# A change to a kernel

A Trainium2 kernel in raw Bass. Each change is traced through the code before it is run; then its result is given, and at the end why.

## The inputs

From the reference program:

~~~python
D_MODEL = 1024
BATCH = 1
SEQ = 1024
DEPTH = 1
NORM_EPS = 1e-6
GLA_HEADS = 4
GLA_DK = 64
GLA_DV = 128
GLA_GATE_RANK = 16
GLA_GATE_TEMP = 16.0
GLA_CHUNK = 64
GLA_KW = GLA_HEADS * GLA_DK
GLA_VW = GLA_HEADS * GLA_DV
HGRN_HEADS = 4
HGRN_DIM = 128
HGRN_CHUNK = 64
HGRN_W = HGRN_HEADS * HGRN_DIM
SSM_D_INNER = D_MODEL
SSM_HEAD_DIM = 64
SSM_HEADS = SSM_D_INNER // SSM_HEAD_DIM
SSM_GROUPS = 4
SSM_STATE = 128
SSM_CONV = 4
SSM_CHUNK = 128
SSM_CONV_DIM = SSM_D_INNER + 2 * SSM_GROUPS * SSM_STATE
N_BRANCHES = 3
MOE_GROUPS = 4
MOE_EXPERTS_PER_GROUP = 8
MOE_EXPERTS = MOE_GROUPS * MOE_EXPERTS_PER_GROUP
MOE_TOP_K = 2
MOE_FF = 512
MOE_BLOCK = 128
IN_SPLITS = (GLA_KW, GLA_KW, GLA_VW, GLA_GATE_RANK, GLA_VW,
             HGRN_W, HGRN_W, HGRN_W, HGRN_W,
             SSM_D_INNER, SSM_CONV_DIM, SSM_HEADS,
             N_BRANCHES * D_MODEL)
kernel_name = "hybrid_gla_hgrn2_ssd_hmoe"
~~~

The reference program's inputs, by name, type and shape:

~~~text
x: float32 [1, 1024, 1024]
norm1_w: float32 [1, 1024]
w_in: float32 [1, 1024, 9760]
gla_gk_up: float32 [1, 16, 256]
gla_gk_bias: float32 [1, 256]
gla_norm_w: float32 [1, 512]
hgrn_lb_logits: float32 [1, 512]
hgrn_norm_w: float32 [1, 512]
ssm_conv_w: float32 [1, 4, 2048]
ssm_conv_b: float32 [1, 2048]
ssm_dt_bias: float32 [1, 16]
ssm_a_log: float32 [1, 16]
ssm_d: float32 [1, 16]
ssm_norm_w: float32 [1, 1024]
w_br_gla: float32 [1, 512, 1024]
w_br_hgrn: float32 [1, 512, 1024]
w_br_ssm: float32 [1, 1024, 1024]
w_out: float32 [1, 1024, 1024]
norm2_w: float32 [1, 1024]
router_group_w: float32 [1, 1024, 4]
router_group_b: float32 [1, 4]
router_expert_w: float32 [1, 1024, 32]
router_expert_b: float32 [1, 32]
moe_w_gate: float32 [1, 32, 1024, 512]
moe_w_up: float32 [1, 32, 1024, 512]
moe_w_down: float32 [1, 32, 512, 1024]
final_norm_w: float32 [1024]
~~~

## The kernel

This version passes the check below. Parts that the changes do not touch are left out, as marked.

~~~python
import math
from contextlib import ExitStack
import numpy as np
import concourse.bass as bass
from concourse import mybir
F32 = mybir.dt.float32
F32R = mybir.dt.float32r
I32 = mybir.dt.int32
U32 = mybir.dt.uint32
U8 = mybir.dt.uint8
ALU = mybir.AluOpType
ACT = mybir.ActivationFunctionType
AX = mybir.AxisListType
P = 128
T = 1024
D = 1024
CH = 128
NCH = T // CH
KT = D // P
# ... lines 20 to 23 left out
SSM_HEADS, SSM_HD, SSM_GROUPS, SSM_STATE, SSM_CONV = 16, 64, 4, 128, 4
N_GROUPS, PER_GROUP = 4, 8
N_EXPERTS, FF = 32, 512
SLAB = 128
# ... lines 28 to 37 left out
def semaphores(nc, ctx, older=()):
    made = list(older)
    def clear():
        numbers = sorted(s.num for s in made)
        first = [n for n in numbers if n - 1 not in numbers]
        last = [n for n in numbers if n + 1 not in numbers]
        for a, z in zip(first, last):
            nc.gpsimd.sem_clear(range(a, z + 1))
        nc.all_engine_barrier()
    ctx.callback(clear)
    def sem(name):
        made.append(ctx.enter_context(nc.semaphore(name)))
        return made[-1]
    return sem
# ... lines 52 to 55 left out
        self.eng, self.sem, self.base, self.n = eng, sem, 0, 0
# ... lines 57 to 65 left out
def norm1_and_decays(nc, io, dr, ident, h_hi, h_lo, w_raw, w_hi, w_lo, x_n, qk_stored):
# ... lines 67 to 73 left out
    with ExitStack() as ctx:
        sb = lambda name, shape, dt=F32: ctx.enter_context(nc.sbuf_tensor(name, shape, dt))
        sem = semaphores(nc, ctx)
        h_f = [sb(f"h_f{b}", [P, KT, CH]) for b in range(2)]
        v_raw = sb("va_raw", [P, KT, P])
        v_hi = sb("va_hi", [P, KT, P], F32R)
        v_lo = sb("va_lo", [P, KT, P], F32R)
# ... lines 81 to 98 left out
        acc = [ctx.enter_context(nc.psum_tensor(f"acc{b}", [P, T], F32)) for b in range(3)]
        tr = ctx.enter_context(nc.psum_tensor("tr", [P, T], F32))
# ... lines 101 to 108 left out
        hf_ready = sem("hf_ready")
        hi_ready = sem("hi_ready")
# ... lines 111 to 114 left out
        v_split = sem("v_split")
# ... lines 116 to 133 left out
        v_hi_ready = sem("v_hi_ready")
        w_hi_ready = sem("w_hi_ready")
        dve_own = sem("dve_own")
# ... lines 137 to 142 stand in the diff
        def _(sp):
            def weights(i):
                if i >= 2:
                    sp.wait_ge(w_split, i - 1)
                sp.dma_start(w_raw[i % 2][:], io["w_in"][:, PAIRS[i]:PAIRS[i] + PAIR]
                             .rearrange("(k p) n -> p k n", p=P)).then_inc(w_loaded[i % 2], 16)
# ... lines 149 to 183 left out
        def _(pool):
# ... lines 185 to 188 left out
            nc.gpsimd.memset(v_raw[:], 0.0).then_inc(v_zero, 1)
# ... lines 190 to 192 left out
            def upper_part(c):
                pool.wait_ge(hf_ready, c + 1)
                nc.gpsimd.tensor_copy(h_hi[:, :, c * CH:(c + 1) * CH], h_f[c % 2][:]).then_inc(hi_ready, 1)
            def upper_w(i):
# ... lines 197 to 200 left out
                nc.gpsimd.tensor_copy(w_hi[b][:], w_raw[b][:]).then_inc(w_hi_ready, 1)
            pool.wait_ge(v_loaded, 32)
            nc.gpsimd.tensor_copy(v_hi[:], v_raw[:]).then_inc(v_hi_ready, 1)
# ... lines 204 to 213 stand in the diff
                pool.wait_ge(w_hi_ready, i + 1)
                nc.gpsimd.tensor_tensor(w_lo[i % 2][:], w_raw[i % 2][:], w_hi[i % 2][:].bitcast(F32), ALU.subtract).then_inc(w_split, 1)
        @block.scalar
        def _(act):
            own = Chain(act, act_own)
            for c in range(1, NX, 2):
# ... lines 220 to 226 stand in the diff
                own.link(nc.scalar.activation(x_n[c % 2][:], x_in[c % NX][:], ACT.Square, accum_out=stat[:, c, 0:1]))
                own.link(nc.scalar.activation(stat[:, c, 0:1], stat[:, c, 0:1], ACT.Ln, scale=1.0 / D, bias=cst[:, 0:1]))
                own.link(nc.scalar.activation(stat[:, c, 1:2], stat[:, c, 0:1], ACT.Exp, scale=-0.5))
                nc.scalar.activation(x_n[c % 2][:], x_in[c % NX][:], ACT.Copy, scale=stat[:, c, 1:2]).then_inc(xn_ready, 1)
# ... lines 231 to 250 left out
            for g in range(QK_T):
# ... lines 252 to 257 left out
                act.dma_start(dr["qk"][g * P:(g + 1) * P, :], x_n[g % 2][:]).then_inc(qk_stored[g % 2], 16)
        @block.vector
        def _(dve):
# ... lines 261 to 263 left out
            def rest(c):
                dve.wait_ge(hi_ready, c + 1)
                nc.vector.tensor_tensor(h_lo[:, :, c * CH:(c + 1) * CH], h_f[c % 2][:],
                                        h_hi[:, :, c * CH:(c + 1) * CH].bitcast(F32), ALU.subtract).then_inc(h_ready, 1)
            def turned(c):
# ... lines 269 to 275 stand in the diff
                nc.vector.tensor_tensor(w_lo[i][:], w_raw[i][:], w_hi[i][:].bitcast(F32), ALU.subtract).then_inc(w_split, 1)
            dve.wait_ge(par_in, 16 * N_PAR)
# ... lines 278 to 292 stand in the diff
            rest_w(1)
            turned(6)
            rest(6)
            turned(7)
# ... lines 297 to 328 left out
            for q in range(N_CHAIN):
# ... lines 330 to 344 left out
                if q <= HF_T:
                    if q >= 3:
                        dve.wait_ge(keys_stored[b], 16 * ((q - 1) // 2))
                    nc.vector.tensor_tensor(keys[b][:], ld[b][:], xs[b][:], ALU.subtract).then_inc(karg_ready, 1)
# ... lines 349 to 352 left out
        @block.tensor
# ... lines 354 to 366 stand in the diff
                    if half == 0 and (q, k) in TURNS:
                        turn(TURNS[q, k])
                    for w, h in ((hi, h_hi), (hi, h_lo), (lo, h_hi)):
                        ins = nc.tensor.matmul(acc[q][:, hs], w[:, k, :], h[:, k, hs], start=k == 0 and w is hi and h is h_hi,
# ... lines 371 to 373 left out
            def tile(q, hi, lo):
                for k in range(KT):
                    for w, h in ((hi, h_hi), (hi, h_lo), (lo, h_hi)):
                        for half in range(2):
                            hs = slice(half * 512, half * 512 + 512)
                            ins = nc.tensor.matmul(acc[q % 3][:, hs], w[:, k, :], h[:, k, hs],
                                                   start=k == 0 and w is hi and h is h_hi,
# ... lines 381 to 387 stand in the diff
                for q in range(FIRST):
                    if half == 0 and q < 2:
                        pe.wait_ge((v_split, w_split)[q], 1)
                    ws = slice((q - 1) * P, q * P)
# ... lines 392 to 413 left out
def project(nc, io, dr, h_hi, h_lo, w_raw, w_hi, w_lo, l_raw, l_hi, l_lo, qk_stored, stored):
    HEAD = [(FIRST_PAIR, "silu", dr["silu_a"][0:PAIR]), (FIRST_PAIR + PAIR, "silu", dr["silu_a"][PAIR:2 * PAIR])]
    LOOPS = [(COL["hq"], 2, "silu", dr["silu_a"][512:1024]),
# ... lines 417 to 423 left out
    with ExitStack() as ctx:
        sb = lambda name, shape, dt=F32: ctx.enter_context(nc.sbuf_tensor(name, shape, dt))
        sem = semaphores(nc, ctx, qk_stored)
# ... lines 427 to 430 left out
        ps = [ctx.enter_context(nc.psum_tensor(f"ps{b}", [P, 2 * T], F32)) for b in range(2)]
        w_loaded = [sem(f"w_loaded{b}") for b in range(2)]
        taps_loaded = [sem(f"taps_loaded{b}") for b in range(2)]
        hi_ready = sem("hi_ready")
# ... lines 435 to 444 left out
        block = ctx.enter_context(nc.Block())
# ... lines 446 to 577 left out
def mixers(nc, io, dr, ident, h_hi, h_lo, l_raw, l_hi, l_lo, stored):
# ... lines 579 to 584 left out
    NH = GLA_HEADS + HG_HEADS
# ... lines 586 to 589 left out
    with ExitStack() as ctx:
        sb = lambda name, shape, dt=F32: ctx.enter_context(nc.sbuf_tensor(name, shape, dt))
        sem = semaphores(nc, ctx, stored)
# ... lines 593 to 598 left out
        tok = sb("b_dt", [P, NCH, 2, SSM_HEADS])
# ... lines 600 to 612 left out
        l_out = many(2, "l_out", [P, 512])
# ... lines 614 to 620 left out
        psum = ctx.enter_context(nc.psum_tensor("psum", [P, 8, 512], F32))
# ... lines 622 to 625 left out
        ya, yb = y_out[:, 0:NH, :], y_out[:, NH:2 * NH, :]
# ... lines 627 to 651 left out
        l_stored = [sem(f"l_stored{b}") for b in range(2)]
# ... lines 653 to 671 left out
        ya_stored = sem("ya_stored")
        yb_stored = sem("yb_stored")
# ... lines 674 to 699 left out
        block = ctx.enter_context(nc.Block())
        turns = lambda c: c // 2 + 1
        def project_stored(eng):
            for b in range(2):
                eng.wait_ge(stored[b], 16 * PROJECT_STORES)
        @block.sync
# ... lines 706 to 711 stand in the diff
                b = c % 2
# ... lines 713 to 759 left out
            for c in range(NCH):
                n = c + 1
                if n < NCH:
# ... lines 763 to 770 left out
                    sp.wait_ge(yt_ready, c + 1)
# ... lines 772 to 778 stand in the diff
                    sp.wait_ge(state_ready, c + 1)
# ... lines 780 to 786 stand in the diff
        def _(pool):
# ... lines 788 to 812 left out
        def _(act):
# ... lines 814 to 818 left out
            def late_hi(t):
                act.wait_ge(l_loaded[t % 2], 16 * (t // 2))
                act.wait_ge(l_done, 2 * (t - 2) + 2)
                nc.scalar.copy(l_hi[t % 2][:], l_raw[t % 2][:]).then_inc(l_hi_ready, 1)
            def late(h):
                t = h // 2
                act.wait_ge(l_done, h + 1)
                if h >= 2:
# ... lines 827 to 834 stand in the diff
                    late_load(t + 3)
# ... lines 836 to 841 left out
            def gla_hgrn_scale(c):
                act.wait_ge(ms_ready, c + 1)
                nc.scalar.activation(flat(ya), mid_ps, ACT.Ln, bias=eps[:]).then_inc(ms_read, 1)
                act.wait_ge(ms_read, c + 1)
                nc.scalar.activation(ya, ya, ACT.Exp, scale=-0.5).then_inc(rs_ready, 1)
            def ssm_squares(c):
                act.wait_ge(yt_ready, c + 1)
                if c:
                    act.wait_ge(yb_stored, 16 * c)
# ... lines 851 to 1295 left out
GU, DN = 4, 2
GK, DK = 2 * KT // GU, FF // P // DN
KEPT = 5
AHEAD = 2
def piece(io, e, p):
    return io["moe"][e, p].rearrange("p (k f) -> p k f", k=GK if p < GU else DK)
def merge_and_route(nc, io, dr, ident, w_raw, y_raw, recs, recs_in):
    HT = T // 2
    HC = NCH // 2
    YK = 16
    BRANCH = ((0, 4), (4, 8), (8, 16))
    DM = D // P
    PIECES, PK = 8, 2
    WP = KT // 2
    OUT0 = (3, 0, 1, 2)
    BATCHES = ((0, 4), (4, 2), (6, 1), (7, 1))
    NL = N_GROUPS + N_EXPERTS
    BIG = 3e38
    N_PAR = 6
# ... lines 1315 to 1320 stand in the diff
        sb = lambda name, shape, dt=F32: ctx.enter_context(nc.sbuf_tensor(name, shape, dt))
        sem = semaphores(nc, ctx)
        y_hi, y_lo = sb("y_hi", [P, YK, HT], F32R), sb("y_lo", [P, YK, HT], F32R)
        w_hi = [sb(f"wb_hi{b}", [P, 2048], F32R) for b in range(2)]
        w_lo = [sb(f"wb_lo{b}", [P, 2048], F32R) for b in range(2)]
        gate = [sb(f"gate{b}", [P, 3, HT]) for b in range(2)]
# ... lines 1327 to 1339 left out
        tok = sb("tok", [P, NCH])
        nth = sb("nth", [P, 1])
        upper, ones = sb("upper", [P, P]), sb("ones", [P, P])
        ml, oh1, oh2, tmp = (sb(n, [P, HC, N_EXPERTS]) for n in ("ml", "oh1", "oh2", "tmp"))
        oh, ohp = (sb(n, [P, NCH, N_EXPERTS]) for n in ("oh", "ohp"))
        gmax, gsum, gidx, m1, m2, i1, i2, e2, w1, w2, r1, r2 = (sb(f"rt_{n}", [P, HC]) for n in range(12))
        gt, gs = sb("gt", [P, HC, N_GROUPS]), sb("gs", [P, HC, N_GROUPS])
        slot = sb("slot", [P, 2, NCH], U32)
        rec = sb("rec", [P, 2, NCH, 4], U32)
        cnt = sb("cnt", [P, N_EXPERTS])
        work, work_i = sb("work_f", [P, 2]), sb("work_i", [P, 2], I32)
        psum = ctx.enter_context(nc.psum_tensor("mpsum", [P, 8, 512], F32))
# ... lines 1352 to 1354 left out
        turn_ps = lambda c, a: psum[:, 6 if c < HC or a == 0 else 5, :]
        lg_ps, rank_ps, cnt_ps = psum[:, 7, 0:NL], psum[:, 4, 0:NCH * N_EXPERTS], psum[:, 0, 0:N_EXPERTS]
        y_part = lambda p: (xh[p - 4][:].rearrange("p (k t) -> p k t", k=PK) if 4 <= p < PIECES
# ... lines 1358 to 1364 left out
        y_flat = lambda b: y_raw[b][:].rearrange("p k f -> p (k f)")
        squared = lambda c: y_flat(c // 2)[:, c % 2 * D:c % 2 * D + D] if c < HC else spare[1][:, 512:512 + D]
        w_loaded = [sem(f"w_loaded{b}") for b in range(2)]
        w_hi_ready = sem("w_hi_ready")
        w_ready = sem("w_ready")
        w0_loaded, w0_hi_ready, w0_ready = sem("w0_loaded"), sem("w0_hi_ready"), sem("w0_ready")
        y_first = [sem(f"y_first{b}") for b in range(PIECES)]
        y_second = [sem(f"y_second{b}") for b in range(4)]
        y_hi_ready = sem("y_hi_ready")
        y_ready = sem("y_ready")
        y_free = sem("y_free")
        gate_loaded = [sem(f"gate_loaded{b}") for b in range(2)]
# ... lines 1377 to 1403 left out
        rank_ready = sem("rank_ready")
        total_ready = sem("total_ready")
        cnt_ready = sem("cnt_ready")
        rec_ready = sem("rec_ready")
        scattered = sem("scattered")
        work_ready = sem("work_ready")
        work_stored = sem("work_stored")
# ... lines 1411 to 1423 stand in the diff
        w0_raw = w_raw[0][:].rearrange("p k n -> p (k n)")
        @block.sync
        def _(sp):
            def weights(s):
                if s >= 2:
                    sp.wait_ge(w_ready, s - 1)
                src = io["w_br"][s % (DM + WP)] if s % (DM + WP) < DM else io["w_o"][s % (DM + WP) - DM]
                sp.dma_start(w_raw[s % 2][:].rearrange("p k n -> p (k n)"), src).then_inc(w_loaded[s % 2], 16)
            def gates(n):
# ... lines 1433 to 1440 stand in the diff
                    sp.wait_ge(h2_ready, HC)
                    sp.wait_ge(hT_ready, 2 * HC)
                sp.dma_start(xh[c % HC][:], io["x"][c * CH:(c + 1) * CH, :]).then_inc(x_loaded, 16)
            def x2_out(c, nth_ready):
                sp.wait_ge(x2_ready, nth_ready + 1)
                sp.dma_start(dr["x2"][c * CH:(c + 1) * CH, :], xh[c % HC][:]).then_inc(x2_stored[c % HC], 16)
# ... lines 1447 to 1492 left out
            for p in range(WP):
                weights(2 * DM + WP + p)
                if p < AHEAD:
# ... lines 1496 to 1498 left out
                    sp.dma_start(y_raw[p][:], piece(io, 0, p)).then_inc(pieces_in, 16)
            for p in range(DN):
                sp.wait_ge(w_ready, 2 * (DM + WP) - 1 + p)
                sp.dma_start(w_raw[p][:], piece(io, 0, GU + p)).then_inc(pieces_in, 16)
            x2_out(HC, HC)
            for c in range(HC + 1, NCH):
# ... lines 1505 to 1515 stand in the diff
                sp.wait_ge(h2_stored[b], 32)
        @block.gpsimd
        def _(pool):
            nc.gpsimd.memset(h2T[:].rearrange("p k t -> p (k t)").bitcast(U32), EMPTY).then_inc(empty_ready, 1)
            nc.gpsimd.iota(it32[:], pattern=[[1, N_EXPERTS]], base=0, channel_multiplier=0, allow_small_or_imprecise_dtypes=True).then_inc(const_ready, 1)
            nc.gpsimd.iota(itg[:], pattern=[[1, N_GROUPS]], base=0, channel_multiplier=0, allow_small_or_imprecise_dtypes=True).then_inc(const_ready, 1)
            nc.gpsimd.iota(grp[:], pattern=[[1, N_GROUPS], [0, PER_GROUP]], base=0, channel_multiplier=0, allow_small_or_imprecise_dtypes=True).then_inc(const_ready, 1)
            nc.gpsimd.iota(tok[:], pattern=[[CH, NCH]], base=0, channel_multiplier=1, allow_small_or_imprecise_dtypes=True).then_inc(const_ready, 1)
# ... lines 1524 to 1526 left out
            nc.gpsimd.memset(rec[:], 0).then_inc(const_ready, 1)
# ... lines 1528 to 1534 left out
            def scatter(i):
                c0, n = BATCHES[i]
# ... lines 1537 to 1550 left out
        def _(act):
# ... lines 1552 to 1597 left out
            def turned(i, c):
                for a in range(2):
                    act.wait_ge(hT_ready, 2 * i + a + 1)
                    if i:
                        act.wait_ge(lg_ready, i)
                    else:
                        act.wait_ge(filled, 16)
                    nc.scalar.copy(h2T[:, 4 * a:4 * a + 4, :].rearrange("p k t -> p (k t)"), turn_ps(c, a)).then_inc(hT_sb, 1)
# ... lines 1606 to 1630 left out
            for i, c in enumerate(OUT0):
                squares(c, i)
            upper_w(DM + WP + 1)
            rstd(0, HC, HC)
# ... lines 1635 to 1642 stand in the diff
            upper_w(2 * (DM + WP) - 2)
            upper_w(2 * (DM + WP) - 1)
# ... lines 1645 to 1651 left out
        def _(dve):
# ... lines 1653 to 1655 left out
            def rest_w(s):
                dve.wait_ge(w_hi_ready, s + 1)
                if s < 2 * DM + WP:
                    hi, lo = w_hi[s % 2][:], w_lo[s % 2][:]
                else:
                    p = s - 2 * DM - WP
                    hi, lo = (t[:].rearrange("p k t -> p (k t)")[:, p * 2048:(p + 1) * 2048] for t in (y_hi, y_lo))
                tt(lo, w_raw[s % 2][:].rearrange("p k n -> p (k n)"), hi.bitcast(F32), ALU.subtract).then_inc(w_ready, 1)
# ... lines 1664 to 1668 left out
            def gated(n):
                dve.wait_ge(gate_ready, n + 1)
                dve.wait_ge(mm_done, steps_done(step_of(n)))
                g, ps, d = gate[n % 2], br_ps(n), n % DM
                tt(g[:, 0:2, :], ps[:, 0:2, :], g[:, 0:2, :], ALU.mult)
                L(tt(g[:, 2, :], ps[:, 2, :], g[:, 2, :], ALU.mult))
                L(tt(g[:, 0, :], g[:, 0, :], g[:, 1, :], ALU.add))
                L(tt(g[:, 0, :], g[:, 0, :], g[:, 2, :], ALU.add))
                L(nc.vector.tensor_copy(m_hi[:, d, :], g[:, 0, :]))
                tt(m_lo[:, d, :], g[:, 0, :], m_hi[:, d, :].bitcast(F32), ALU.subtract).then_inc(merged_ready, 1)
            def x2(c, done):
# ... lines 1680 to 1689 left out
            def logits_in(i, c):
                dve.wait_ge(rstd_ready, 1 if c < HC else c - HC + 2)
                dve.wait_ge(lg_ready, i + 1)
                stt(lg[:, c, :], lg_ps, stat[:, 1, c:c + 1], rb[:], ALU.mult, ALU.add).then_inc(lg_in, 1)
# ... lines 1694 to 1703 left out
            def pick_group(i):
                c0, n = BATCHES[i]
                dve.wait_ge(lg_in, c0 + n)
                g4, e32 = lg[:, c0:c0 + n, 0:N_GROUPS], lg[:, c0:c0 + n, N_GROUPS:NL]
                L(red(gmax[:, 0:n], g4, ALU.max))
                tt(gt[:, 0:n, :], g4, b4(gmax, n), ALU.subtract).then_inc(gate_arg, 1)
                first_max(gidx, g4, gmax, itg, n, N_GROUPS, gs[:, 0:n, :])
                L(tt(tmp[:, 0:n, :], row(grp, n, N_EXPERTS), b32(gidx, n), ALU.is_equal))
                L(tt(ml[:, 0:n, :], e32, tmp[:, 0:n, :], ALU.mult))
                L(ts(tmp[:, 0:n, :], tmp[:, 0:n, :], BIG, -BIG, ALU.mult, ALU.add))
                L(tt(ml[:, 0:n, :], ml[:, 0:n, :], tmp[:, 0:n, :], ALU.add))
                L(red(m1[:, 0:n], ml[:, 0:n, :], ALU.max))
            def pick_first(i):
                n = BATCHES[i][1]
                first_max(i1, ml[:, 0:n, :], m1, it32, n, N_EXPERTS, tmp[:, 0:n, :])
                L(tt(oh1[:, 0:n, :], row(it32, n, N_EXPERTS), b32(i1, n), ALU.is_equal))
                L(ts(tmp[:, 0:n, :], oh1[:, 0:n, :], -BIG, None, ALU.mult))
                L(tt(ml[:, 0:n, :], ml[:, 0:n, :], tmp[:, 0:n, :], ALU.add))
                L(red(m2[:, 0:n], ml[:, 0:n, :], ALU.max))
                tt(e2[:, 0:n], m2[:, 0:n], m1[:, 0:n], ALU.subtract).then_inc(pick_arg, 1)
            def pick_second(i):
                c0, n = BATCHES[i]
                first_max(i2, ml[:, 0:n, :], m2, it32, n, N_EXPERTS, tmp[:, 0:n, :])
                L(tt(oh2[:, 0:n, :], row(it32, n, N_EXPERTS), b32(i2, n), ALU.is_equal))
                L(tt(oh[:, c0:c0 + n, :], oh1[:, 0:n, :], oh2[:, 0:n, :], ALU.add))
# ... lines 1729 to 1736 stand in the diff
                dve.wait_ge(pick_exp, i + 1)
# ... lines 1738 to 1755 stand in the diff
            rest_w0(first, w0_hi_ready, w0_ready)
# ... lines 1757 to 1775 left out
            for i, c in enumerate(OUT0):
                x2(c, i)
            rest_w(DM + WP + 1)
# ... lines 1779 to 1794 stand in the diff
                pick_group(i)
                pick_first(i)
                pick_second(i)
            x2(HC, HC)
            places(0)
            h2(HC, 2)
            logits_in(HC, HC)
            x2(HC + 1, HC + 1)
# ... lines 1803 to 1820 stand in the diff
            f3 = fl.rearrange("p (e s) -> p e s", s=7)
            L(tt(f3, cnt[:].unsqueeze(2).to_broadcast([P, N_EXPERTS, 7]), slab, ALU.is_gt))
# ... lines 1823 to 1831 left out
        def _(pe):
            def turn_rows(i, c, a):
                if a == 0:
                    pe.wait_ge(x2_ready, i + 1)
                read = 2 * i + a if i < HC else 2 * i if i == HC else 2 * i + a - 1
# ... lines 1837 to 1851 left out
            def rank(i):
                c0, n = BATCHES[i]
# ... lines 1854 to 1856 left out
                nc.tensor.matmul(out, ones[:], ohp[:, c0:c0 + n, :].rearrange("p c e -> p (c e)"), start=False, stop=True).then_inc(rank_ready, 1)
            def merge(n):
# ... lines 1859 to 1864 left out
                if n in (DM, DM + 1):
# ... lines 1866 to 1887 stand in the diff
                s = DM + p
                hi, lo = w_hi[s % 2], w_lo[s % 2]
                pe.wait_ge(w_ready, s + 1)
                for c in OUT0:
                    if p == 0 and c != HC - 1:
                        pe.wait_ge(merged_ready, DM - 1 if c == 0 else DM)
                    for k in (2 * p, 2 * p + 1):
                        pe.wait_ge(merged_ready, k + 1)
                        for q, (m, w) in enumerate(((m_hi, hi), (m_hi, lo), (m_lo, hi))):
                            for half in range(2):
                                at = (k - 2 * p) * D + half * 512
# ... lines 1899 to 1943 left out
            rank(2)
            logits(NCH - 1)
            rank(3)
            pe.wait_ge(total_ready, 1)
            nc.tensor.matmul(cnt_ps, ones[:], cnt[:], start=True, stop=True).then_inc(cnt_ready, 1)
def experts_first_slabs(nc, io, dr, ident, dn_raw, gu_raw, x2_kept, x2_tail, final_w, recs, recs_in, todo, todo_in, pairs, pairs_in):
    LAST = N_EXPERTS - 1
    FK = FF // P
    with ExitStack() as ctx:
        sb = lambda name, shape, dt=F32: ctx.enter_context(nc.sbuf_tensor(name, shape, dt))
        sem = semaphores(nc, ctx, [recs_in])
# ... lines 1955 to 1962 left out
        g_ps = ctx.enter_context(nc.psum_tensor("g_ps", [P, FF], F32))
        u_ps = ctx.enter_context(nc.psum_tensor("u_ps", [P, FF], F32))
# ... lines 1965 to 1974 left out
        dn_hi_ready = sem("dn_hi_ready")
        dn_ready = sem("dn_ready")
        dn_used = sem("dn_used")
        x2_in = sem("x2_in")
        gathered = [sem(f"gathered{b}") for b in range(2)]
        scattered = [sem(f"scattered{b}") for b in range(2)]
        xT_ready = sem("xT_ready")
        xT_hi_ready = sem("xT_hi_ready")
        xT_split = sem("xT_split")
        silu_ready = sem("silu_ready")
        hid_ready = sem("hid_ready")
        hT_ready = sem("hT_ready")
        hT_hi_ready = sem("hT_hi_ready")
# ... lines 1988 to 1994 stand in the diff
        first = lambda e: e == 0
# ... lines 1996 to 2001 left out
        def _(sp):
            def gate_up(e):
                for p in range(GU):
# ... lines 2005 to 2007 left out
                    else:
                        sp.dma_start(gu_raw[p][:], piece(io, e, p)).then_inc(gu_in[p], 16)
# ... lines 2010 to 2200 left out
def experts_further_slabs(nc, io, dr, ident, todo, todo_in, pairs, pairs_in):
    FK = FF // P
    with ExitStack() as ctx:
        sb = lambda name, shape, dt=F32: ctx.enter_context(nc.sbuf_tensor(name, shape, dt))
        sem = semaphores(nc, ctx)
        wg, wu, wdn = sb("xwg", [P, KT, FF]), sb("xwu", [P, KT, FF]), sb("xwd", [P, FK, D])
        rec = sb("xrec", [P, 4], U32)
# ... lines 2208 to 2211 left out
        g_ps = ctx.enter_context(nc.psum_tensor("xg_ps", [P, FF], F32))
        u_ps = ctx.enter_context(nc.psum_tensor("xu_ps", [P, FF], F32))
# ... lines 2214 to 2219 left out
        gathered = sem("gathered")
# ... lines 2221 to 2229 left out
        scattered = sem("scattered")
# ... lines 2231 to 2233 left out
        block = ctx.enter_context(nc.Block())
        def slabs(eng, body, ahead=None, behind=None):
# ... lines 2236 to 2306 left out
        def _(pe):
            def body(n, place, expert):
# ... lines 2309 to 2323 left out
                for k in range(FK):
                    for half in range(2):
                        hs = slice(half * 512, half * 512 + 512)
                        ins = nc.tensor.matmul(y_ps[:, hs], hT[:, k, :], wdn[:, k, hs], start=k == 0, stop=k == FK - 1)
# ... lines 2328 to 2334 stand in the diff
        sq = sb("fsq", [P, D])
        stat = sb("fstat", [P, NCH, 2])
        cst = sb("fcst", [P, 1])
        both = [ctx.enter_context(nc.psum_tensor(f"both{b}", [P, D], F32)) for b in range(len(ON_PE))]
# ... lines 2339 to 2346 left out
        block = ctx.enter_context(nc.Block())
        @block.sync
        def _(sp):
            for c in range(NCH):
                sp.wait_ge(y_ready, c + 1)
                sp.dma_start(out[c * CH:(c + 1) * CH, :], pairs[c][:, 1, :]).then_inc(stored, 16)
# ... lines 2353 to 2395 left out
def build(nc, io, out):
    dr = {name: nc.dram_tensor(f"s_{name}", shape, dt).ap() for name, shape, dt in (
        ("qk", [512, T], F32),
        ("silu_a", [1024, T], F32),
# ... lines 2400 to 2410 stand in the diff
        ("pairs", [2 * T, D], F32))}
    with ExitStack() as ctx:
        ctx.enter_context(nc.allow_non_contiguous_dma(reason="small parameters, one element for a partition"))
        ident = ctx.enter_context(nc.sbuf_tensor("ident", [P, P], F32))
        with ExitStack() as front:
            h_hi, h_lo = (front.enter_context(nc.sbuf_tensor(n, [P, KT, T], F32R)) for n in ("h_hi", "h_lo"))
            with ExitStack() as pairs:
                two = lambda name, dt: [pairs.enter_context(nc.sbuf_tensor(f"{name}{b}", [P, KT, PAIR], dt)) for b in range(2)]
                w_parts = two("w_raw", F32), two("w_hi", F32R), two("w_lo", F32R)
                x_n = [pairs.enter_context(nc.sbuf_tensor(f"x_n{b}", [P, D], F32)) for b in range(2)]
                qk_stored, stored = ([ctx.enter_context(nc.semaphore(f"{n}{b}")) for b in range(2)] for n in ("qk_stored", "stored"))
# ... lines 2422 to 2424 left out
                project(nc, io, dr, h_hi, h_lo, *w_parts, *late_parts, qk_stored, stored)
            mixers(nc, io, dr, ident, h_hi, h_lo, *late_parts, stored)
        many = lambda n, name, shape: [ctx.enter_context(nc.sbuf_tensor(f"{name}{b}", shape, F32, side="right")) for b in range(n)]
        dn_raw, gate_raw = many(DN, "dn_raw", [P, DK, D]), many(AHEAD, "gate_raw", [P, GK, FF])
        recs = ctx.enter_context(nc.sbuf_tensor("recs", [P, N_EXPERTS, 4], U32, side="right"))
        recs_in, todo_in = (ctx.enter_context(nc.semaphore(n)) for n in ("recs_in", "todo_in"))
        pairs_in = [ctx.enter_context(nc.semaphore(f"pairs_in{c}")) for c in range(NCH)]
        merge_and_route(nc, io, dr, ident, dn_raw, gate_raw, recs, recs_in)
        x2_kept = many(KEPT, "x2_kept", [P, D])
        x2_tail = [dn_raw[n // DK][:, n % DK, :] for n in range(NCH - KEPT)]
        final_w = dn_raw[DN - 1][:, DK - 1, :]
        gu_raw = gate_raw + many(GU - AHEAD, "up_raw", [P, GK, FF])
        todo = ctx.enter_context(nc.sbuf_tensor("todo", [1, 2 * 16], I32, side="right"))
        pairs = [t[:].rearrange("p k f -> p (k f)").rearrange("p (a d) -> p a d", a=2) for t in gu_raw]
        experts_first_slabs(nc, io, dr, ident, dn_raw, gu_raw, x2_kept, x2_tail, final_w, recs, recs_in, todo, todo_in, pairs, pairs_in)
        pairs += [t[:] for t in many(NCH - GU, "pairs", [P, 2, D])]
        experts_further_slabs(nc, io, dr, ident, todo, todo_in, pairs, pairs_in)
        finish(nc, out, ident, [kept[:] for kept in x2_kept] + x2_tail, final_w, todo_in, pairs, pairs_in)
def kernel(**inputs):
    import concourse.bacc as bacc
    from concourse.bass_utils import run_bass_kernel_spmd
    layer = {name: np.ascontiguousarray(a[0]) for name, a in inputs.items() if name != "final_norm_w"}
    layer["final_norm_w"] = np.ascontiguousarray(inputs["final_norm_w"])
# ... lines 2448 to 2450 left out
    gate, up, down = (layer.pop(f"moe_w_{n}") for n in ("gate", "up", "down"))
# ... lines 2452 to 2461 left out
    io = {name: nc.dram_tensor(name, a.shape, mybir.dt.from_np(a.dtype), kind="ExternalInput").ap() for name, a in layer.items()}
# ... lines 2463 to 2466 left out
~~~

## The check

Each version is built for the chip and then run in the instruction-level simulator with its race detector on. The run must end, and the outputs must be finite and agree with the reference within bounds. A version can fail by a data race, a semaphore race, a deadlock, NaN or inf, wrong values, a read of memory that it has not written, or a refusal by the build. The simulator fills memory that was never written with NaN and refuses most reads of bytes that still belong to an earlier tile.

## Change 1, to the kernel above

~~~diff
--- before.py
+++ after.py
@@ -137,6 +137,8 @@
         act_own = sem("act_own")
         pool_own = sem("pool_own")
         block = ctx.enter_context(nc.Block())
+        def turn_ps(c):
+            return acc[2][:] if c < NCH // 2 and c % 2 else tr[:]
         def x_rows(eng, c):
             eng.dma_start(x_in[c % NX][:], io["x"][c * CH:(c + 1) * CH, :]).then_inc(x_loaded[c % NX], 16)
         @block.sync
@@ -204,10 +206,9 @@
             upper_part(0)
             upper_part(1)
             upper_w(0)
-            upper_part(2)
-            upper_part(3)
             upper_w(1)
             for c in range(4, NCH):
+                pool.wait_ge(hi_ready, c)
                 upper_part(c)
             for i in range(2, len(PAIRS)):
                 upper_w(i)
@@ -220,7 +221,13 @@
                 x_rows(act, c)
             nc.scalar.preload_act_table_set(EXP_LN_SET)
             act.wait_ge(c_ready, 2)
+            def upper_part(c):
+                act.wait_ge(hf_ready, c + 1)
+                nc.scalar.copy(h_hi[:, :, c * CH:(c + 1) * CH], h_f[c % 2][:]).then_inc(hi_ready, 1)
             for c in range(NCH):
+                if c == NCH // 2:
+                    upper_part(2)
+                    upper_part(3)
                 act.wait_ge(x_loaded[c % NX], 16 * (c // NX + 1))
                 if c >= 2:
                     act.wait_ge(xT_ready, c - 1)
@@ -269,7 +276,7 @@
                 dve.wait_ge(xT_ready, c + 1)
                 if c >= 2:
                     dve.wait_ge(h_ready, c - 1)
-                nc.vector.tensor_tensor(h_f[c % 2][:], tr[:].rearrange("p (k t) -> p k t", t=CH),
+                nc.vector.tensor_tensor(h_f[c % 2][:], turn_ps(c).rearrange("p (k t) -> p k t", t=CH),
                                         norm_w[:].unsqueeze(2).to_broadcast([P, KT, CH]), ALU.mult).then_inc(hf_ready, 1)
             def rest_w(i):
                 dve.wait_ge(w_hi_ready, i + 1)
@@ -278,15 +285,15 @@
             turned(0)
             turned(1)
             rest(0)
-            dve.wait_ge(v_hi_ready, 1)
-            nc.vector.tensor_tensor(v_lo[:], v_raw[:], v_hi[:].bitcast(F32), ALU.subtract).then_inc(v_split, 1)
+            rest(1)
             turned(2)
-            rest(1)
             turned(3)
             rest(2)
             rest(3)
+            dve.wait_ge(v_hi_ready, 1)
+            nc.vector.tensor_tensor(v_lo[:], v_raw[:], v_hi[:].bitcast(F32), ALU.subtract).then_inc(v_split, 1)
+            rest_w(0)
             turned(4)
-            rest_w(0)
             rest(4)
             turned(5)
             rest(5)
@@ -354,13 +361,14 @@
         def _(pe):
             def turn(c):
                 pe.wait_ge(xn_ready, c + 1)
-                if c >= 1:
-                    pe.wait_ge(hf_ready, c)
+                read = c - 1 if c < NCH // 2 else c
+                if read > 0:
+                    pe.wait_ge(hf_ready, read)
                 for k in range(KT):
-                    ins = nc.tensor.transpose(tr[:, k * P:(k + 1) * P], x_n[c % 2][:, k * P:(k + 1) * P], ident[:])
+                    ins = nc.tensor.transpose(turn_ps(c)[:, k * P:(k + 1) * P], x_n[c % 2][:, k * P:(k + 1) * P], ident[:])
                 ins.then_inc(xT_ready, 1)
             FIRST = 3
-            TURNS = {(0, 4): NCH // 2 + 1, (1, 2): NCH // 2 + 2, (2, 0): NCH // 2 + 3}
+            TURNS = {(0, 2): NCH // 2, (0, 7): NCH // 2 + 1, (1, 4): NCH // 2 + 2, (2, 1): NCH // 2 + 3}
             def half_tile(q, half, hi, lo):
                 hs = slice(half * 512, half * 512 + 512)
                 for k in range(KT):
@@ -381,7 +389,7 @@
                                                    stop=k == KT - 1 and w is lo, skip_group_check=True)
                 ins.then_inc(mm_done, 1)
             pe.wait_ge(ident_ready, 1)
-            for c in range(NCH // 2 + 1):
+            for c in range(NCH // 2):
                 turn(c)
             for half in range(2):
                 pe.wait_ge(h_ready, NCH // 2 * (half + 1))
@@ -706,6 +714,9 @@
         def _(sp):
             def tiles(ap, c):
                 return ap[:, c * CH:(c + 1) * CH].rearrange("(k p) t -> p k t", p=P)
+            def y_rows(c, k):
+                half, at = divmod(c * CH, 512)
+                return dr["y"][half, :, k:k + 8, at:at + CH]
             def load_b(c):
                 sp.dma_start(b_in[c % 2][:], tiles(dr["cum"], c)).then_inc(b_loaded[c % 2], 16)
             def load_qk(c):
@@ -772,7 +783,7 @@
                     load_x(n)
                     load_z(n)
                 sp.wait_ge(ya_ready, c + 1)
-                sp.dma_start(dr["y"][0:1024, c * CH:(c + 1) * CH].rearrange("(k p) t -> p k t", p=P), ya).then_inc(ya_stored, 16)
+                sp.dma_start(y_rows(c, 0), ya).then_inc(ya_stored, 16)
                 if n < NCH:
                     load_g(n)
                 if c + 2 < NCH:
@@ -780,7 +791,7 @@
                     load_b(c + 2)
                     load_qk(c + 2)
                 sp.wait_ge(yb_ready, c + 1)
-                sp.dma_start(dr["y"][1024:2048, c * CH:(c + 1) * CH].rearrange("(k p) t -> p k t", p=P), yb).then_inc(yb_stored, 16)
+                sp.dma_start(y_rows(c, 8), yb).then_inc(yb_stored, 16)
             sp.wait_ge(ya_stored, 16 * NCH)
             sp.wait_ge(yb_stored, 16 * NCH)
         @block.gpsimd
@@ -827,8 +838,7 @@
                     act.wait_ge(l_stored[h % 2], 16 * (h // 2))
                 nc.scalar.copy(l_out[h % 2][:], psum[:, late_bank(h), :]).then_inc(l_evicted, 1)
                 act.wait_ge(l_evicted, h + 1)
-                act.dma_start(dr["gates"][t * P:(t + 1) * P, (h % 2) * 512:(h % 2) * 512 + 512], l_out[h % 2][:])\
-                    .then_inc(l_stored[h % 2], 16)
+                act.dma_start(dr["gates"][h % 2, t % 8, :, t // 8, :], l_out[h % 2][:]).then_inc(l_stored[h % 2], 16)
                 if h % 2 and t + 2 < LATE_T:
                     late_hi(t + 2)
                 if h % 2 == 0 and h >= 2 and t + 3 < LATE_T:
@@ -1315,6 +1325,8 @@
     N_CONST = 10
     def step_of(n):
         return n if n < DM else n + WP
+    def beside(n):
+        return 2 <= n - DM < 2 + HC
     def steps_done(s):
         return s + 1 if s < DM + WP else s
     with ExitStack() as ctx:
@@ -1411,13 +1423,12 @@
         pieces_in = sem("pieces_in")
         dve_own = sem("dve_own")
         act_own = sem("act_own")
-        block = ctx.enter_context(nc.Block())
+        block = ctx.enter_context(nc.Block(no_gpsimd_drain=True))
         def y_piece(eng, p):
             half, q = divmod(p, PIECES)
             if half:
                 eng.wait_ge(y_ready, p - 7 if p < PIECES + 4 else p - 3)
-            eng.dma_start(y_part(p), dr["y"][q * PK * P:(q + 1) * PK * P, half * HT:(half + 1) * HT]
-                          .rearrange("(k p) t -> p k t", p=P)).then_inc(y_second[p % 4] if half else y_first[p], 16)
+            eng.dma_start(y_part(p), dr["y"][half, :, q * PK:(q + 1) * PK, :]).then_inc(y_second[p % 4] if half else y_first[p], 16)
         W0 = 8 * P
         first = lambda t: t[:, 0:W0]
         second = lambda t: t[:, W0:2048]
@@ -1433,8 +1444,7 @@
                 if n >= 2:
                     sp.wait_ge(merged_ready, n - 1)
                 half, d = divmod(n, DM)
-                sp.dma_start(gate[n % 2][:], dr["gates"].rearrange("(g r) t -> r g t", g=3)[d * P:(d + 1) * P, :, half * HT:(half + 1) * HT])\
-                    .then_inc(gate_loaded[n % 2], 16)
+                sp.dma_start(gate[n % 2][:], dr["gates"][half, d]).then_inc(gate_loaded[n % 2], 16)
             def x_rows(c):
                 if c >= HC:
                     sp.wait_ge(x2_stored[c % HC], 16)
@@ -1505,11 +1515,11 @@
                 h2_out(c - 1, c - 1)
                 x2_out(c, c)
             h2_out(NCH - 1, NCH - 1)
+            sp.wait_ge(scattered, 16 * 2 * NCH)
+            sp.dma_start(recs[:], dr["table"].rearrange("(s e) w -> s e w", e=N_EXPERTS)[0:SLAB]).then_inc(recs_in, 16)
             sp.wait_ge(work_ready, 1)
             sp.dma_start(dr["work"], work_i[0:16, :]).then_inc(work_stored, 16)
             sp.wait_ge(work_stored, 16)
-            sp.wait_ge(scattered, 16 * 2 * NCH)
-            sp.dma_start(recs[:], dr["table"].rearrange("(s e) w -> s e w", e=N_EXPERTS)[0:SLAB]).then_inc(recs_in, 16)
             sp.wait_ge(pieces_in, 16 * (AHEAD + DN))
             for b in range(HC):
                 sp.wait_ge(x2_stored[b], 32)
@@ -1635,8 +1645,8 @@
             for n in range(DM, 2 * DM):
                 if n > DM:
                     sigmoid(n)
-                if 1 <= n - DM <= HC:
-                    turned(n - DM - 1, OUT0[n - DM - 1])
+                if beside(n):
+                    turned(n - DM - 2, OUT0[n - DM - 2])
                 upper_w(step_of(n) + 2)
             nc.scalar.preload_act_table_set(EXP_LN_SET)
             exps(0)
@@ -1729,8 +1739,13 @@
                 for c in range(max(c0, 1), c0 + n):
                     L(tt(ohp[:, c, :], ohp[:, c - 1, :], oh[:, c - 1, :], ALU.add))
                 dve.sem_inc(oh_ready, 1)
-            def places(i):
+            def records():
+                for pick in range(2):
+                    L(nc.vector.tensor_copy(rec[:, pick, :, 0], tok[:]))
+                    L(nc.vector.tensor_scalar_add(rec[:, pick, :, 1], tok[:], float(pick * T)))
+            def weights(i):
                 c0, n = BATCHES[i]
+                cs = slice(c0, c0 + n)
                 dve.wait_ge(gate_exp, i + 1)
                 L(red(gsum[:, 0:n], gt[:, 0:n, :], ALU.add))
                 L(nc.vector.reciprocal(gsum[:, 0:n], gsum[:, 0:n]))
@@ -1738,18 +1753,17 @@
                 L(nc.vector.tensor_scalar_add(w1[:, 0:n], e2[:, 0:n], 1.0))
                 L(nc.vector.reciprocal(w1[:, 0:n], w1[:, 0:n]))
                 L(tt(w1[:, 0:n], w1[:, 0:n], gsum[:, 0:n], ALU.mult))
-                L(tt(w2[:, 0:n], w1[:, 0:n], e2[:, 0:n], ALU.mult))
+                L(nc.vector.tensor_copy(rec[:, 0, cs, 2].bitcast(F32), w1[:, 0:n]))
+                L(tt(rec[:, 1, cs, 2].bitcast(F32), w1[:, 0:n], e2[:, 0:n], ALU.mult))
+            def places(i):
+                c0, n = BATCHES[i]
                 dve.wait_ge(rank_ready, i + 1)
                 rank = rank_ps[:, c0 * N_EXPERTS:(c0 + n) * N_EXPERTS].rearrange("p (c e) -> p c e", e=N_EXPERTS)
-                for pick, (o1, ix, r, w) in enumerate(((oh1, i1, r1, w1), (oh2, i2, r2, w2))):
-                    cs = slice(c0, c0 + n)
+                for pick, (o1, ix, r) in enumerate(((oh1, i1, r1), (oh2, i2, r2))):
                     L(tt(ml[:, 0:n, :], rank, o1[:, 0:n, :], ALU.mult))
                     L(red(r[:, 0:n], ml[:, 0:n, :], ALU.add))
                     L(stt(r[:, 0:n], r[:, 0:n], float(N_EXPERTS), ix[:, 0:n], ALU.mult, ALU.add))
-                    L(nc.vector.tensor_copy(slot[:, pick, cs], r[:, 0:n]))
-                    L(nc.vector.tensor_copy(rec[:, pick, cs, 0], tok[:, cs]))
-                    L(nc.vector.tensor_scalar_add(rec[:, pick, cs, 1], tok[:, cs], float(pick * T)))
-                    nc.vector.tensor_copy(rec[:, pick, cs, 2].bitcast(F32), w[:, 0:n]).then_inc(rec_ready, 1)
+                    nc.vector.tensor_copy(slot[:, pick, c0:c0 + n], r[:, 0:n]).then_inc(rec_ready, 1)
             def rest_w0(part, hi_ready, ready):
                 dve.wait_ge(hi_ready, 1)
                 tt(part(w_lo[0][:]), part(w0_raw), part(w_hi[0][:]).bitcast(F32), ALU.subtract).then_inc(ready, 1)
@@ -1779,16 +1793,20 @@
             for c in OUT0:
                 h2(c, 1)
             for n in range(DM, 2 * DM):
-                gated(n)
+                if n < 2 * DM - 1:
+                    gated(n)
                 rest_w(step_of(n) + 2)
-                if 1 <= n - DM <= HC:
-                    logits_in(n - DM - 1, OUT0[n - DM - 1])
-                if n == DM + HC:
+                if beside(n):
+                    logits_in(n - DM - 2, OUT0[n - DM - 2])
+                if n == DM + 2:
+                    records()
+                if n == DM + HC + 1:
                     pick_group(0)
-                if n == DM + HC + 1:
+                if n == DM + HC + 2:
                     pick_first(0)
-                if n == DM + HC + 2:
-                    pick_second(0)
+            gated(2 * DM - 1)
+            pick_second(0)
+            weights(0)
             rest_w(2 * (DM + WP) - 2)
             rest_w(2 * (DM + WP) - 1)
             def picks(i):
@@ -1803,18 +1821,23 @@
             h2(HC + 1, 3)
             logits_in(HC + 1, HC + 1)
             picks(1)
+            weights(1)
             x2(HC + 2, HC + 2)
             places(1)
             h2(HC + 2, 4)
             logits_in(HC + 2, HC + 2)
-            picks(2)
+            pick_group(2)
+            pick_first(2)
             x2(HC + 3, HC + 3)
+            pick_second(2)
+            weights(2)
             places(2)
             logits_in(HC + 3, HC + 3)
             picks(3)
             tt(cnt[:], ohp[:, NCH - 1, :], oh[:, NCH - 1, :], ALU.add).then_inc(total_ready, 1)
+            weights(3)
+            places(3)
             h2(HC + 3, 5)
-            places(3)
             dve.wait_ge(cnt_ready, 1)
             L(nc.vector.tensor_copy(cnt[:], cnt_ps))
             dve.wait_ge(slab_ready, 2)
@@ -1866,22 +1889,21 @@
                     pe.wait_ge(x2_ready, HC - 1 + n - DM)
                 elif n >= 2:
                     pe.wait_ge(merged_ready, n - 1)
-                beside = 1 <= n - DM <= HC
-                i = n - DM - 1
+                i = n - DM - 2
                 for br, (k0, k1) in enumerate(BRANCH):
                     for k in range(k0, k1):
                         if n == 0 and k == W0 // P:
                             pe.wait_ge(w_ready, 1)
                         if n % DM == 0 and k % PK == 0:
                             pe.wait_ge(y_ready, PIECES * half + (k // PK + 1))
-                        if beside and k == 12:
+                        if beside(n) and k == 12:
                             logits(i)
                         for q, (w, y) in enumerate(((hi, y_hi), (hi, y_lo), (lo, y_hi))):
                             ins = nc.tensor.matmul(ps[:, br, :], w[:, k * P:(k + 1) * P], y[:, k, :], start=k == k0 and q == 0,
                                                    stop=k == k1 - 1 and q == 2)
                     if n == 2 * DM - 1 and br < 2:
                         ins.then_inc(y_free, 1)
-                    if beside and br < 2:
+                    if beside(n) and br < 2:
                         turn_rows(i, OUT0[i], br)
                 ins.then_inc(mm_done, 1)
             def out_piece(p):
@@ -1988,7 +2010,7 @@
         hT_split = sem("hT_split")
         y_ready = sem("y_ready")
         passed = sem("passed")
-        block = ctx.enter_context(nc.Block())
+        block = ctx.enter_context(nc.Block(no_gpsimd_drain=True))
         def experts(body):
             for e in range(N_EXPERTS):
                 body(e, e % 2, e // 2)
@@ -2328,7 +2350,7 @@
                 ins.then_inc(d_done, 1)
             slabs(pe, body)
 def finish(nc, out, ident, x2, final_w, todo_in, pairs, pairs_in):
-    ON_PE = (1, 3, 4, 6)
+    ON_PE = (2, 3, 5, 6)
     with ExitStack() as ctx:
         sb = lambda name, shape, dt=F32: ctx.enter_context(nc.sbuf_tensor(name, shape, dt))
         sem = semaphores(nc, ctx, [todo_in] + pairs_in)
@@ -2400,11 +2422,11 @@
         ("silu_b", [1536, T], F32),
         ("v", [T, 1024], F32),
         ("xbc", [2048, T], F32),
-        ("gates", [3072, T], F32),
+        ("gates", [2, D // P, P, 3, T // 2], F32),
         ("k_hg", [512, T], F32),
         ("cum", [768, T], F32),
         ("dt", [16, T], F32), ("b_ssm", [16, T], F32),
-        ("y", [2048, T], F32),
+        ("y", [2, P, 16, T // 2], F32),
         ("x2", [T, D], F32), ("h2", [T, D], F32),
         ("table", [N_EXPERTS * T, 4], U32),
         ("work", [16, 2], I32),
~~~

### Trace

1. The hunks in order.
- norm1: `turn_ps(c)` puts transposes 1 and 3 in `acc[2]`, the rest in `tr`.
- Pool drops `upper_part(2)`/`(3)` and waits on `hi_ready` for c≥4. ACT takes those two parts.
- DVE reads `turn_ps(c)`; `rest(1)`, `v_lo` and `rest_w(0)` move.
- PE: new `hf_ready` threshold, new `TURNS`, turn 4 moves inside the tiles.
- mixers: `y` and `gates` stores use new DRAM shapes; merge loads follow.
- Two Blocks get `no_gpsimd_drain=True`.
- merge: SP loads `recs` before `work`; turns and logits shift to n=10..13; `gated(15)`, `pick_second(0)` move; `places` splits into `records`, `weights`, `places`; the tail is reordered.
- finish: `ON_PE` values.

2. Does `hi_ready`, now raised by two engines, let a wait pass on the wrong increment? Pool supplies 1 and 2. DVE runs `turned(0) turned(1) rest(0) rest(1) turned(2)`, and `rest(1)` waits for `hi_ready` 2. ACT's `upper_part(2)` waits for `hf_ready` 3, raised by `turned(2)`, which is queued behind that wait. So 1 and 2 precede ACT's 3 and 4. Pool's c=4 waits for `hi_ready` 4, then `hf_ready` 5; c=7 waits for 7. Every value has one possible source.

3. Does ACT block the chain? Before c=4 it has produced x_n 0..3. `upper_part(3)` needs `hf_ready` 4: `turned(3)` needs `xT_ready` 4 and `h_ready` 2. PE `turn(3)` needs `xn_ready` 4 and `hf_ready` 2. All are available without ACT's later work. The `h_f` slots: `turned(4)` rewrites `h_f[0]` after `h_ready` 3, and `rest(2)` had waited for `hi_ready` 3, so ACT's read is complete. Copy appears in every activation set according to the Trainium skill's ScalarE page, so the preload does no harm.

4. Are the PSUM turns guarded? Turn 1 writes `acc[2]`, first use, no wait. Turn 2 writes `tr` after `hf_ready` 1 (chunk 0 read). Turn 3 writes `acc[2]` after 2. Turn 4 writes `tr` after 4, turn 5 after 5, turn 7 after 7. Each tensor is [P,1024] F32, 4 KiB, two whole banks, so DVE on one and PE on the other do not collide. Tile q=2 reuses `acc[2]` after `h_ready` 4, past `turned(3)`.

5. Does moving turn 4 inside tile 0 deadlock? PE first needs `h_ready` 4: `rest(3)` precedes `turned(4)` on DVE. Tile 0 needs `v_split` 1, which DVE issues after `rest(3)` with Pool's `v_hi_ready` coming before `upper_part(0)`. Turn 5 at (0,7) needs `hf_ready` 5: `turned(4)` waits for `rest_w(0)`, fed by Pool's `upper_w(0)`, and `xT_ready` 5 from (0,2). Turn 6 at (1,4) needs `turned(5)`, behind `rest(4)`, fed by Pool. Turn 7 at (2,1) needs `turned(6)`, behind `rest_w(1)`, fed by `upper_w(1)`. No cycle.

6. Layout of `y`: c=5 gives half 1, at 128; the store covers `[P,8,128]`, matching `ya` with NH=8; `yb` uses k 8..15. The load `[half, :, 2q:2q+2, :]` is [P,2,512], the same rows as `(k p)` earlier. Layout of `gates`: tile t=17, old rows 2176.., is g=2, d=1; new index `[h%2, 1, :, 2, :]`. The load `[half, d]` is [P,3,512], the shape of `gate`. The sizes 2·128·16·512 and 2·8·128·3·512 equal the old ones. Whether other lines index either tensor is not printed; nothing shown does.

7. Turn and logit shift: `beside(n)` is n=10..13 with i=0..3 on PE, ACT and DVE alike. At n=10 PE turns after branches 0 and 1, then logits at k=12. ACT issued `upper_w(14)` and `(15)` at n=8, 9, so PE's step 14 has weights; `upper_w(16)` comes behind `turned(0)`, which PE satisfies inside n=10. At n=13 `logits_in(3)` runs before `pick_group(0)`, whose `lg_in` threshold is 4. Bank 6 for turns and 7 for logits stay. SP's `x_rows(HC)` waits for `hT_ready` 8, now met in n=13; its place in SP's queue is left out.

8. Can `rest_w(21)` before `gated(15)` stall? PE n=15 needs `merged_ready` 14 and step 19's weights, both earlier on DVE. `y_free` for the y_hi region comes inside n=15, before `mm_done`. Nothing printed makes it need `gated(15)`. `rest_w(21)` writes y_lo k 4..7, branch 1, already released by that time if ACT's left-out wait follows `y_free`; that wait is not altered.

9. Routing data. `records()` runs at n=10 on `tok` and `rec`, set by Pool's iota and memset. Those stand near the head of Pool's section in this Block; the DVE `const_ready` wait is not among the printed loop or `pick_group` lines, so it lies in left-out code. `weights(0)` waits for `gate_exp` 1 and `pick_exp` 1; ACT's `exps(0)` sits before `upper_w(22)`, fed by `pick_group(0)` at n=13 and `pick_first(0)` at n=14. No cycle with `rest_w(22)`.

10. Is `rec` complete when `rec_ready` rises? Every DVE write of `rec` is inside `L(...)` and precedes `places(i)`, where each pick still increments once, two per batch. Column 2 gets w1 for pick 0 and w1·e2 for pick 1, the former w2. Later `weights` calls touch other chunks than those a scatter is reading.

11. Buffer reuse in the tail. `places(0)` reads oh1, i1, oh2, i2 before `picks(1)`; `places(1)` precedes `pick_group(2)`; `places(2)` precedes `picks(3)`; `weights(i)` precedes the next overwrite of gt and e2. For bank 4, rank(i+1) waits on `oh_ready` from a `pick_second` later in DVE's queue than `places(i)`, so PE's write and DVE's read stay apart.

12. Tail liveness. `pick_second(2)` now follows x2(7). PE's `rank(2)` stands directly before `logits(7)`, after the turns that need x2(7), so no loop forms. `weights(1)` now precedes x2(6): it needs ACT's `exps(1)` not to stand behind squares of chunk 6. That ACT order is left out; it is the least protected point. `h2(7)` last feeds only `h2_out(7)`, ahead of the `work` store.

13. SP reads `table` after `scattered` 256, as before, into `recs` with its own `recs_in`. Without a Pool drain, the merge scatters are still awaited by that line. For the experts' Block the closing waits are left out. `ON_PE` keeps length 4, so `both` keeps its 8 banks.

14. Weighing: no printed line yields a fault. The riskiest new access is ACT's write of h_hi chunks 2 and 3 with the shared `hi_ready`, closed by `rest(1)` ahead of `turned(2)`. The remaining doubts are the left-out ACT order around `exps(1)` and the undrained Pool. The forecast is a pass.

Verdict before the run: it passes the check (chance of passing: 79 in 100).

### Result

The version failed with a semaphore race.

~~~text
SemaphoreRace: Pool (I-10884) drains, which waits for semaphore $139  to reach 32, the software DGE's count for the DMAs it queued on it, but the semaphore is at 0 after being decremented or cleared by Pool (I-10873) without a dma_reset: on hardware Pool is still waiting (dma_reset the semaphore before clearing it).
~~~

## Trying a fix

The message says that a Pool drain, I-10884, waits for $139 to reach 32, the count of software-DGE DMAs queued on it, while Pool's I-10873 has already set it to 0 without a `dma_reset`. `clear()` runs when the ExitStack closes, after the Block has ended: `nc.gpsimd.sem_clear`, then `nc.all_engine_barrier()`. The change put `no_gpsimd_drain=True` on two Blocks, so Pool reaches the clear undrained and its next drain still expects the old count. That every DMA was awaited, as trace step 13 argues for `scattered`, does not settle that account. The printed lines do not name $139; `y_second`, at two loads for each semaphore, is one likely candidate. A repair can drain Pool before `clear()`. Both Blocks carry the slip, so both get the ordinary drain; `clear()` itself is right for the other phases.

~~~diff
--- before.py
+++ after.py
@@ -1424,5 +1424,5 @@
         dve_own = sem("dve_own")
         act_own = sem("act_own")
-        block = ctx.enter_context(nc.Block(no_gpsimd_drain=True))
+        block = ctx.enter_context(nc.Block())
         def y_piece(eng, p):
             half, q = divmod(p, PIECES)
@@ -2011,5 +2011,5 @@
         y_ready = sem("y_ready")
         passed = sem("passed")
-        block = ctx.enter_context(nc.Block(no_gpsimd_drain=True))
+        block = ctx.enter_context(nc.Block())
         def experts(body):
             for e in range(N_EXPERTS):
~~~

With the ordinary Block end, Pool drains while its DMA semaphores still hold their counts, and only then does `clear()` set them to 0, as in the version that passed. No count or buffer changes. The remaining risk is a second fault in what ran after the stop, such as the experts' phase or the new `ON_PE`, or wrong values from the new `y` and `gates` layouts; the trace found none there, so a pass is likely. Chance of passing: 88 in 100.

The patched version passed the check.

The run confirms that an ordinary Block end ahead of `clear()` removes the message; the patched version was not run on a chip. The patch cures the fault and gives up the change's skipped drains in both Blocks. Neither line was tested alone, and neither the message nor the printed lines tell which of the two Blocks led to it, so that both were at fault is not shown. The cause's "the count of software-DGE DMAs queued on it" misreads 32: at 16 for each DMA that is two DMAs. Pool as the issuer of the `y_second` loads is a guess at left-out lines.

## Why change 1 failed

The deciding rule comes from the message: a semaphore that software DGE DMAs from Pool count on may not be cleared without a `dma_reset` while a later Pool drain still has to wait for its count. Otherwise hardware Pool would still be waiting. Before the change, the drain at the close of each `nc.Block()` came ahead of `clear()`, which the ExitStack runs after the Block has closed, and settled those counts.

The trace in hindsight. Step 13 drew a wrong conclusion from a true sentence: "Without a Pool drain, the merge scatters are still awaited by that line." It checked only that the DMA data had landed, at SP's `sp.wait_ge(scattered, 16 * 2 * NCH)`, and assumed that the drain had no other work. For the experts' Block it stopped at "the closing waits are left out". A wait on another engine does not settle the count that Pool's own drain uses.

The printed `clear()` showed the danger. It clears every semaphore in `made` from Pool after the Block ends, and the `scattered` semaphores of both stages came from `sem`, so each was in the list of its own stage. They show only which semaphores to check: which one is $139 is not printed. Step 1 listed the flag, but no step followed it to `sem_clear` and then to a later drain.

Step 14's "no printed line yields a fault" was therefore false. It named the undrained Pool as a doubt, yet ranked ACT's `h_hi` write as the riskiest access.

To carry over. When a Block gains `no_gpsimd_drain=True`, list every semaphore that software DGE DMAs from Pool increment and check that none is cleared without a `dma_reset` before the next Pool drain has waited for it, even when another engine has waited for the full count.
